# A change to a kernel

A Trainium2 kernel in Tile. Each change is traced through the code before it is run; then its result is given, and at the end why.

## The inputs

From the reference program:

~~~python
D_MODEL = 1024
BATCH = 1
SEQ = 256
DEPTH = 1
ATTN_HEADS = 8
ATTN_WIDTH = D_MODEL // 2
ATTN_HEAD_DIM = ATTN_WIDTH // ATTN_HEADS
MLSTM_HEADS = 4
MLSTM_WIDTH = D_MODEL - ATTN_WIDTH
MLSTM_HEAD_DIM = MLSTM_WIDTH // MLSTM_HEADS
IN_COLS = 3 * ATTN_WIDTH + 2 * MLSTM_WIDTH
CONV_WIDTH = 4
MLSTM_CHUNK = 64
MOBA_BLOCK = 256
MOBA_TOPK = 3
MOBA_QCHUNK = 32
D_FF = ((8 * D_MODEL // 3 + 127) // 128) * 128
N_MOD = 9
EPS = 1e-6
kernel_name = 'hymba_moba_mlstm_macaron_adaln'
_first_inputs = setup_inputs
_narrow_inputs = setup_inputs
~~~

The reference program's inputs, by name, type and shape:

~~~text
x: float32 [1, 256, 1024]
c: float32 [1, 1024]
w_ada: float32 [1, 1024, 9216]
b_ada: float32 [1, 9216]
ffn1_norm: float32 [1, 1024]
ffn1_w_gate: float32 [1, 1024, 2816]
ffn1_w_up: float32 [1, 1024, 2816]
ffn1_w_down: float32 [1, 2816, 1024]
mix_norm: float32 [1, 1024]
w_in: float32 [1, 1024, 2560]
conv_w: float32 [1, 4, 512]
conv_b: float32 [1, 512]
w_q_m: float32 [1, 4, 128, 128]
w_k_m: float32 [1, 4, 128, 128]
w_v_m: float32 [1, 4, 128, 128]
w_if: float32 [1, 1536, 8]
b_if: float32 [1, 8]
mlstm_norm: float32 [1, 512]
mlstm_skip: float32 [1, 512]
attn_norm: float32 [1, 512]
w_out: float32 [1, 1024, 1024]
ffn2_norm: float32 [1, 1024]
ffn2_w_gate: float32 [1, 1024, 2816]
ffn2_w_up: float32 [1, 1024, 2816]
ffn2_w_down: float32 [1, 2816, 1024]
final_norm: float32 [1024]
~~~

## The kernel

This version passes the check below. Parts that the changes do not touch are left out, as marked.

~~~python
from contextlib import ExitStack
import numpy as np
import concourse.bass as bass
import concourse.tile as tile
from concourse import mybir
from concourse._compat import with_exitstack
from concourse.masks import make_identity
F32 = mybir.dt.float32
F32R = mybir.dt.float32r
BF16 = mybir.dt.bfloat16
AF = mybir.ActivationFunctionType
ALU = mybir.AluOpType
AX = mybir.AxisListType
P = 128
T = 256
D = 1024
ND = 8
NF = 22
NFA = (8, 0, 3)
W = T + 2
NH = 4
AH = 8
EPS = 1e-6
# ... lines 24 to 31 left out
C_MN = 124
C_SK = 128
C_AN = 132
C_BIF = 136
NSM = 137
@with_exitstack
def layer(ctx: ExitStack, tc: tile.TileContext, i, out: bass.AP):
    nc = tc.nc
    act, dve, pool, pe, sp = nc.scalar, nc.vector, nc.gpsimd, nc.tensor, nc.sync
    cst = ctx.enter_context(tc.tile_pool(name="cst", bufs=1))
    wp = ctx.enter_context(tc.tile_pool(name="wp", bufs=1))
    tmp = ctx.enter_context(tc.tile_pool(name="tmp", bufs=3))
    psp = ctx.enter_context(tc.tile_pool(name="psp", bufs=1, space=bass.MemoryType.PSUM))
    cnt = [0]
# ... lines 46 to 52 stand in the diff
        return tmp.tile([P, T], dt, tag=tag, name=nm(tag), bufs=bufs)
    def as32(ap):
        return ap.bitcast(F32)
    def const(shape, dt, name):
        return cst.tile(shape, dt, tag=name, name=name)
    def dma(out, in_):
        return tc.keep_in_program_order(sp.dma_start(out, in_))
    def tables(name):
        tc.keep_in_program_order(act.preload_act_table_set(name))
    c_row = wp.tile([1, D], F32, tag="ada", name="c_row", bufs=3)
    x_sb = const([P, ND, T], F32, "x")
    sm = const([P, NSM], F32, "sm")
    dma(c_row, i["c"])
    dma(x_sb[:, 0:4], i["x"][:, 0:4])
    dma(x_sb[:, 4:8], i["x"][:, 4:8])
    dma(sm, i["small"])
    eps_t = const([P, 1], F32, "eps")
    dve.memset(eps_t, EPS)
    tables("natural_log_exp_and_others")
# ... lines 72 to 75 left out
    ident = const([P, P], F32, "ident")
    make_identity(nc, ident)
    pw = bank("a")
    for _ in range(5):
        pe.matmul(pw[:, 0:P], ident, ident, start=True, stop=True)
    c_bc = const([P, D], F32, "c_bc")
    for k in range(2):
        pc = bank("m")
        pe.matmul(pc, ones_1, c_row[:, k * 512:(k + 1) * 512], start=True, stop=True)
        act.activation(c_bc[:, k * 512:(k + 1) * 512], pc, AF.Copy)
# ... lines 86 to 91 left out
    maskt = const([P, T], F32, "maskt")
    pool.memset(maskt, 0.0)
    pool.affine_select(out=maskt, in_=maskt, compare_op=ALU.is_ge, fill=NEG, base=0,
                       pattern=[[1, T]], channel_multiplier=-1)
    ohc = const([P, NH, NH], F32, "ohc")
    pool.memset(ohc, 0.0)
    for h in range(NH):
        pool.memset(ohc[:, h, h:h + 1], 1.0)
    oh32 = const([36, NH, P], F32, "oh32")
    pool.memset(oh32, 0.0)
    for base in (0, 32):
        pool.affine_select(out=oh32, in_=oh32, compare_op=ALU.not_equal, fill=1.0, base=base,
                           pattern=[[1, NH], [0, P]], channel_multiplier=-1)
# ... lines 105 to 128 stand in the diff
        return hi[:, b0:b0 + n], lo[:, b0:b0 + n]
    def mm3(ps, w, b0, xh, xl, start, stop):
        hi, lo = part(w, b0, P)
        pe.matmul(ps, hi, xh, start=start, stop=False, skip_group_check=True)
        pe.matmul(ps, lo, xh, start=False, stop=False, skip_group_check=True)
        pe.matmul(ps, hi, xl, start=False, stop=stop, skip_group_check=True)
    mod = const([P, 72], F32, "mod")
    b1 = const([P, 72], F32, "b1")
    dve.tensor_scalar(b1, sm[:, 0:72], 1.0, None, ALU.add)
    gs = [const([P, ND], F32, f"gs{k}") for k in range(3)]
    sh = [const([P, ND], F32, f"sh{k}") for k in range(3)]
    gt = [const([P, ND], F32, f"gt{k}") for k in range(3)]
    NCOL = [C_N1, C_N2, C_N3]
    def ada(col, on_pool=False):
        t = wp.tile([P, D], F32, tag="ada", name=nm("ada"), bufs=3)
        dma(t, i["ada"][col])
        if on_pool:
            pr = wp.tile([P, D], F32, tag="prod", name=nm("prod"), bufs=1)
            pool.tensor_tensor(pr, t, c_bc, ALU.mult)
            junk = wp.tile([P, D], BF16, tag="junk2", name=nm("junk"), bufs=1)
            act.activation(junk, pr, AF.Copy, accum_out=mod[:, col:col + 1])
        else:
            junk = wp.tile([P, D], BF16, tag="junk", name=nm("junk"), bufs=1)
            dve.scalar_tensor_tensor(junk, t, 1.0, c_bc, ALU.mult, ALU.mult,
                                     accum_out=mod[:, col:col + 1])
    def ada_norm_fin(k, a, b):
        s0 = 24 * k
        dve.tensor_tensor(sh[k][:, a:b], mod[:, s0 + a:s0 + b], sm[:, s0 + a:s0 + b], ALU.add)
        t = tmp.tile([P, ND], F32, tag="fin", name=nm("fin"), bufs=2)
        dve.tensor_tensor(t[:, a:b], mod[:, s0 + 8 + a:s0 + 8 + b], b1[:, s0 + 8 + a:s0 + 8 + b], ALU.add)
        dve.tensor_tensor(gs[k][:, a:b], t[:, a:b], sm[:, NCOL[k] + a:NCOL[k] + b], ALU.mult)
    def ada_gate_fin(k):
        s0 = 24 * k + 16
        dve.tensor_tensor(gt[k], mod[:, s0:s0 + 8], b1[:, s0:s0 + 8], ALU.add)
        if k != 1:
            dve.tensor_scalar(gt[k], gt[k], 0.5, None, ALU.mult)
    def norm_jobs(k, on_pool=False):
        r = [lambda c=c: ada(24 * k + c, on_pool or c % 2) for c in range(16)]
        return r + [lambda: ada_norm_fin(k, 0, 8)]
    def gate_jobs(k, on_pool=False):
        r = [lambda c=c: ada(24 * k + 16 + c, on_pool or c % 2) for c in range(8)]
        return r + [lambda: ada_gate_fin(k)]
    def newton(r0, v, shape, tag):
        q = tmp.tile(shape, F32, tag="nw" + tag, name=nm("nw"), bufs=1)
        dve.scalar_tensor_tensor(q, r0, -0.5, r0, ALU.mult, ALU.mult)
        dve.tensor_tensor(q, q, v, ALU.mult)
        dve.scalar_tensor_tensor(r0, q, 1.5, r0, ALU.add, ALU.mult)
    def rstd_of(parts, scale=1.0, tag="m", pre=True):
        ps = bank(tag)[:, 0:T]
        for n, s in enumerate(parts):
            pe.matmul(ps, ones_m, s, start=(n == 0), stop=(n == len(parts) - 1))
        v = t256("rv", bufs=1)
        dve.tensor_scalar(v, ps, scale, EPS, ALU.mult, ALU.add)
        r = t256("rr", bufs=2)
        l = t256("rl", bufs=1)
        if pre:
            tables("natural_log_exp_and_others")
        act.activation(l, ps, AF.Ln, bias=eps_t, scale=scale)
        act.activation(r, l, AF.Exp, scale=-0.5)
        newton(r, v, [P, T], "x")
        return r
    hh = const([P, ND, W], F32R, "hh")
    hl = const([P, ND, W], F32R, "hl")
    def norm_h(k, d, r):
        t = t256("ht")
        dve.scalar_tensor_tensor(t, x_sb[:, d], gs[k][:, d:d + 1], r, ALU.mult, ALU.mult)
        act.activation(hh[:, d, 0:T], t, AF.Identity, bias=sh[k][:, d:d + 1])
        dve.scalar_tensor_tensor(hl[:, d, 0:T], t, sh[k][:, d:d + 1], as32(hh[:, d, 0:T]), ALU.add, ALU.subtract)
    def pre_h(k, d):
        act.activation(hh[:, d, 0:T], x_sb[:, d], AF.Copy, scale=gs[k][:, d:d + 1])
        dve.scalar_tensor_tensor(hl[:, d, 0:T], x_sb[:, d], gs[k][:, d:d + 1], as32(hh[:, d, 0:T]),
                                 ALU.mult, ALU.subtract)
    def pre_shift(k):
        for c in range(2):
            act.activation(hh[:, :, T + c], sh[k], AF.Copy)
            dve.tensor_tensor(hl[:, :, T + c], sh[k], as32(hh[:, :, T + c]), ALU.subtract)
    def hilo(hi, lo, src):
        act.activation(hi, src, AF.Copy)
        dve.tensor_tensor(lo, src, as32(hi), ALU.subtract)
    acc = const([P, T], F32, "acc")
    def add_sq(d, eng):
        s = t256("sq", bufs=3)
        act.activation(s, x_sb[:, d], AF.Square)
        if d == 0:
            eng.tensor_copy(acc, s)
        elif d < ND - 1:
            eng.tensor_tensor(acc, acc, s, ALU.add)
        return s
    def residual(d, ps, g, k):
        dve.scalar_tensor_tensor(x_sb[:, d], ps, g[:, d:d + 1], x_sb[:, d], ALU.mult, ALU.add)
        if k is None:
            s = add_sq(d, pool)
            pool.tensor_scalar(fin_u[0][:, d], x_sb[:, d], sm[:, C_NF + d:C_NF + d + 1], None, ALU.mult)
            return s
        if d == ND - 1:
# ... lines 224 to 230 left out
    def finish(gh, gl, ft, g, u):
        s = t256("sl")
        act.activation(s, g, AF.Silu)
        m = t256("gm")
        dve.tensor_tensor(m, s, u, ALU.mult)
        hilo(gh[:, ft], gl[:, ft], m)
    def finish_pre(gh, gl, ft, g, u, r):
        c = tmp.tile([P, 1], F32, tag="col", name=nm("col"), bufs=3)
        act.activation(c, g[:, T:T + 1], AF.Copy)
        t = t256("ht")
        dve.tensor_tensor(t, r, g[:, 0:T], ALU.mult)
        s = t256("sl")
        act.activation(s, t, AF.Silu, bias=c)
        t2 = t256("ht")
        dve.tensor_tensor(t2, r, u[:, 0:T], ALU.mult)
# ... lines 246 to 268 stand in the diff
                            mm3(ps[ft][:, g * T:(g + 1) * T], w, b0, hh[:, d, 0:T], hl[:, d, 0:T],
# ... lines 270 to 290 stand in the diff
                pb = bank(ring[ft % 8])
                for d in range(ND):
                    for g in range(2):
                        b0 = (d * 2 + g) * P
# ... lines 295 to 300 stand in the diff
            for d in range(ND):
                pd = bank(ring[d % 8])
# ... lines 303 to 310 stand in the diff
    nxt_sq = [None]
    def sider(jobs, n):
        def side():
            for _ in range(n):
                if jobs:
                    jobs.pop(0)()
        return side
    sqs = []
    for d in range(ND):
        s = t256("sq", bufs=3) if d % 2 else t256("gm")
        if d % 2:
            dve.tensor_tensor(s, x_sb[:, d], x_sb[:, d], ALU.mult)
        else:
# ... lines 324 to 340 stand in the diff
                sp.dma_start(out[:, d - 1:d + 1], u[:, d - 1:d + 1])
# ... lines 342 to 401 stand in the diff
        dve.tensor_tensor(t, r, px[h][:, 0:T], ALU.mult)
        act.activation(xm[:, h, 3:T + 3], t, AF.Identity, bias=col)
        cv = t256("gm")
        cw = C_CW + h * 4
        act.activation(cv, xm[:, h, 0:T], AF.Identity, bias=sm[:, C_CB + h:C_CB + h + 1], scale=sm[:, cw:cw + 1])
# ... lines 407 to 525 stand in the diff
            pe.matmul(ps[e][:, T:384], ident_b, maskq, start=False, stop=True, skip_group_check=True)
        mx = tmp.tile([P, 4], F32, tag="mx", name=nm("mx"), bufs=2)
        for e in range(2):
# ... lines 529 to 535 stand in the diff
            act.activation(pr[:, e, 0:P], ps[e][:, 0:P], AF.Exp, bias=mx[:, e:e + 1], scale=sc,
                           accum_out=su[:, e:e + 1])
            act.activation(pr[:, e, P:384], ps[e][:, P:384], AF.Exp, bias=mx[:, 2 + e:3 + e], scale=sc,
                           accum_out=su[:, 2 + e:3 + e])
        dve.reciprocal(ri, su)
# ... lines 541 to 549 stand in the diff
            for s in range(2):
                ss = slice(s * P, (s + 1) * P)
                o = pb[:, s * T:(s + 1) * T]
# ... lines 553 to 635 stand in the diff
                mm3(po[d // 2][:, (d % 2) * T:(d % 2 + 1) * T], w, (k2 * 8 + d) * P, mh[:, k, 0:T], ml[:, k, 0:T],
                    start=(n == 0 and k2 == 0 and d % 2 == 0), stop=(n == 3 and k2 == 1))
    side(99)
    L["pre_shift"](2)
    for d in range(8):
        nxt_sq[0] = residual(d, po[d // 2][:, (d % 2) * T:(d % 2 + 1) * T], L["gt"][1], 2)
def _pack(a):
    f = np.float32
    def c(x):
        return np.ascontiguousarray(x)
    def cols(v):
        return v.reshape(-1, P).T
    r = {}
    r["x"] = c(a["x"][0].T.reshape(ND, P, T).transpose(1, 0, 2))
    r["c"] = c(a["c"].reshape(1, D))
    r["ada"] = c(a["w_ada"][0].T.reshape(72, P, D))
    sm = np.zeros((P, NSM), f)
    sm[:, 0:72] = cols(a["b_ada"][0])
    sm[:, C_N1:C_N1 + 8] = cols(a["ffn1_norm"][0])
    sm[:, C_N2:C_N2 + 8] = cols(a["mix_norm"][0])
    sm[:, C_N3:C_N3 + 8] = cols(a["ffn2_norm"][0])
    sm[:, C_NF:C_NF + 8] = cols(a["final_norm"])
    sm[:, C_CW:C_CW + 16] = a["conv_w"][0].reshape(4, NH, P).transpose(2, 1, 0).reshape(P, 16)
    sm[:, C_CB:C_CB + 4] = cols(a["conv_b"][0])
    sm[:, C_MN:C_MN + 4] = cols(a["mlstm_norm"][0])
    sm[:, C_SK:C_SK + 4] = cols(a["mlstm_skip"][0])
    sm[:, C_AN:C_AN + 4] = cols(a["attn_norm"][0])
    sm[0:4, C_BIF] = a["b_if"][0][0:4]
    sm[32:36, C_BIF] = a["b_if"][0][4:8]
    r["small"] = sm
    for n, k, nfa, per in (("1", "ffn1", NFA[0], 1), ("2", "ffn2", NFA[2], 2)):
        gu = np.stack([a[f"{k}_w_gate"][0], a[f"{k}_w_up"][0]])
        gu = gu.reshape(2, ND, P, NF, P)
        ga = gu[:, :, :, :nfa].transpose(1, 2, 3, 0, 4).reshape(ND // per, per, P, nfa * 2 * P)
        r["guA" + n] = c(ga.transpose(0, 2, 1, 3).reshape(ND // per, P, -1))
        r["guB" + n] = c(gu[:, :, :, nfa:].transpose(3, 2, 1, 0, 4).reshape(NF - nfa, P, 2048))
        dn = a[f"{k}_w_down"][0].reshape(NF, P, ND, P).transpose(2, 0, 1, 3)
        r["dn" + n] = c(dn.reshape(11, 16, P, P).transpose(0, 2, 1, 3).reshape(11, P, 2048))
    wi = a["w_in"][0].reshape(ND, P, 20, P)
    def kouter(w):
        return c(w.reshape(2, 4, P, 512).transpose(0, 2, 1, 3).reshape(2, P, 2048))
    r["wqk"] = c(np.stack([wi[:, :, 0:4], wi[:, :, 4:8]]).transpose(3, 2, 1, 0, 4).reshape(4, P, 2048))
    r["wv"] = c(wi[:, :, 8:12].reshape(ND, P, 2, T).transpose(2, 1, 0, 3).reshape(2, P, 2048))
    r["wxm"] = kouter(wi[:, :, 12:16])
    r["wz"] = c(wi[:, :, 16:20].reshape(ND, P, 2, 2, P).transpose(2, 1, 0, 3, 4).reshape(2, P, 2048))
# ... lines 681 to 688 stand in the diff
    wif[:, :, 32:36] = w[:, :, 4:8]
    r["wif"] = wif
    return r
def kernel(**inputs):
    import concourse.bacc as bacc
    from concourse.bass_utils import run_bass_kernel_spmd
    arrays = _pack({k: np.asarray(v) for k, v in inputs.items()})
    nc = bacc.Bacc("TRN2", target_bir_lowering=False, num_devices=1)
    ins = {k: nc.dram_tensor("in_" + k, v.shape, mybir.dt.from_np(v.dtype), kind="ExternalInput").ap()
           for k, v in arrays.items()}
    out = nc.dram_tensor("out", (P, ND, T), F32, kind="ExternalOutput").ap()
    with tile.TileContext(nc) as tc:
# ... lines 701 to 703 left out
    return np.ascontiguousarray(o.transpose(2, 1, 0).reshape(1, T, D))
TC={'schedule_with_timeline_sim':True}
~~~

## The check

Each version is built for the chip and then run in the instruction-level simulator with its race detector on. The run must end, and the outputs must be finite and agree with the reference within bounds. A version can fail by a data race, a semaphore race, a deadlock, NaN or inf, wrong values, a read of memory that it has not written, or a refusal by the build. The simulator fills memory that was never written with NaN and refuses most reads of bytes that still belong to an earlier tile. Tile gives a tile its slot at its first write; tiles of one tag take their slots in the order in which the code first writes them, while other ready work may be reordered; a deadlock over slots is found when the kernel is built.

## Change 1, to the kernel above

~~~diff
--- before.py
+++ after.py
@@ -46,7 +46,7 @@
     def nm(s):
         cnt[0] += 1
         return f"{s}_{cnt[0]}"
-    BANKS = {"b": 2, "m": 3, "a": 3}
+    BANKS = {"b": 2, "m": 2, "a": 4}
     def bank(tag):
         return psp.tile([P, 512], F32, tag=tag, name=nm("ps" + tag), bufs=BANKS[tag])
     def t256(tag="t", dt=F32, bufs=2):
@@ -105,24 +105,48 @@
     ohr = const([36, NH, P], F32R, "ohr")
     dve.tensor_copy(ohr, oh32)
     SP = 1024
-    def load(src, cuts=1):
-        n = src.shape[-1]
-        raw = wp.tile([P, 2048], F32, tag="raw", name=nm("raw"), bufs=4)
-        for k in range(cuts):
-            dma(raw[:, k * n // cuts:(k + 1) * n // cuts], src[:, k * n // cuts:(k + 1) * n // cuts])
-        return raw[:, 0:n]
-    def split(raw):
-        parts = []
-        n = raw.shape[-1]
-        for b in range(0, n, SP):
-            m = min(SP, n - b)
-            hi = wp.tile([P, SP], F32R, tag="whi", name=nm("whi"), bufs=5)
-            lo = wp.tile([P, SP], F32R, tag="wlo", name=nm("wlo"), bufs=5)
-            src = raw[:, b:b + m]
-            act.activation(hi[:, 0:m], src, AF.Copy)
-            dve.tensor_tensor(lo[:, 0:m], src, as32(hi[:, 0:m]), ALU.subtract)
-            parts.append((hi, lo))
-        return parts
+    chunks = [i["guA1"][d] for d in range(ND)]
+    chunks += [i["guB1"][n] for n in range(NF - NFA[0])]
+    chunks += [i["dn1"][n] for n in range(11)]
+    chunks += [i["wxm"][n] for n in range(2)] + [i["wz"][n] for n in range(2)]
+    chunks += [i["wqk"][0], i["wqk"][1], i["wv"][0], i["wqk"][2], i["wqk"][3], i["wv"][1]]
+    chunks += [i["wout"][n] for n in (2, 3, 0, 1)]
+    chunks += [i["guA2"][n] for n in range(4)]
+    chunks += [i["guB2"][n] for n in range(NF - NFA[2])]
+    chunks += [i["dn2"][n] for n in range(11)]
+    raws, parts, used = [], [], [0]
+    def raw_tile():
+        return wp.tile([P, 2048], F32, tag="raw", name=nm("raw"), bufs=4)
+    def load_to(n):
+        while len(raws) <= min(n, len(chunks) - 1):
+            src = chunks[len(raws)]
+            n1 = src.shape[-1]
+            raw = raw_tile()[:, 0:n1]
+            cuts = 1 if raws else 2
+            for k in range(cuts):
+                sl = slice(k * n1 // cuts, (k + 1) * n1 // cuts)
+                dma(raw[:, sl], src[:, sl])
+            raws.append(raw)
+    def split_to(n):
+        while len(parts) <= min(n, len(chunks) - 1):
+            raw = raws[len(parts)]
+            n1 = raw.shape[-1]
+            w = []
+            for b in range(0, n1, SP):
+                m = min(SP, n1 - b)
+                hi = wp.tile([P, SP], F32R, tag="whi", name=nm("whi"), bufs=5)
+                lo = wp.tile([P, SP], F32R, tag="wlo", name=nm("wlo"), bufs=5)
+                src = raw[:, b:b + m]
+                act.activation(hi[:, 0:m], src, AF.Copy)
+                dve.tensor_tensor(lo[:, 0:m], src, as32(hi[:, 0:m]), ALU.subtract)
+                w.append((hi, lo))
+            parts.append(w)
+    def weights(ahead=3):
+        n = used[0]
+        used[0] += 1
+        load_to(n + ahead)
+        split_to(n + 1)
+        return parts[n]
     def part(w, b0, n):
         hi, lo = w[b0 // SP]
         b0 %= SP
@@ -246,23 +270,29 @@
         m = t256("gm")
         dve.scalar_tensor_tensor(m, t2, u[:, T:T + 1], s, ALU.add, ALU.mult)
         hilo(gh[:, ft], gl[:, ft], m)
-    ring = ["b", "m", "a", "b", "m", "a", "m", "a"]
-    def ffn(k, src, side, nxt):
-        guA, guB, dn = src
+    ring = ["b", "m", "a", "a", "b", "m", "a", "a"]
+    def ffn(k, side, nxt):
         nfa = NFA[k]
         with tc.tile_pool(name=f"g{k}", bufs=1) as gp:
             gh = gp.tile([P, NF, T], F32R, name=f"gh{k}")
             gl = gp.tile([P, NF, T], F32R, name=f"gl{k}")
             if k == 0:
-                ps = [bank(t) for t in ring]
-                r = r1
-                for d in range(ND):
+                def prep(d):
                     ada(d, d > 0)
                     ada(8 + d)
-                    raw = load(guA[d], 2 if d == 0 else 1)
+                    load_to(d)
                     ada_norm_fin(0, d, d + 1)
-                    norm_h(k, d, r)
-                    w = split(raw)
+                    norm_h(k, d, r1)
+                    split_to(d)
+                ps = [bank(t) for t in ring]
+                prep(0)
+                for d in range(ND):
+                    if d + 1 < ND:
+                        prep(d + 1)
+                        w = parts[d]
+                        used[0] += 1
+                    else:
+                        w = weights(1)
                     for ft in range(nfa):
                         for g in range(2):
                             b0 = (ft * 2 + g) * P
@@ -270,21 +300,22 @@
                                 start=(d == 0 and g == 0), stop=(d == ND - 1))
                 late = [lambda ft=ft: finish(gh, gl, ft, ps[ft][:, 0:T], ps[ft][:, T:2 * T]) for ft in range(nfa)]
             else:
-                ps = [bank(t) for t in ("a", "a", "a", "m", "b", "b")]
+                ps = [bank(t) for t in ("a", "a", "a", "a", "b", "b")]
                 for d in range(ND):
                     if d % 2 == 0:
-                        w = split(load(guA[d // 2]))
+                        w = weights()
                     for n in range(6):
                         mm3(ps[n][:, 0:W], w, (d % 2 * 6 + n) * P, hh[:, d], hl[:, d],
                             start=(d == 0), stop=(d == ND - 1))
-                r = rstd_of([acc, nxt_sq[0]])
+                    if d == 1:
+                        r = rstd_of([acc, nxt_sq[0]])
                 for d in range(ND):
                     norm_h(k, d, r)
                 late = [lambda ft=ft: finish_pre(gh, gl, ft, ps[2 * ft], ps[2 * ft + 1], r) for ft in range(nfa)]
             for ft in range(nfa, NF):
                 if late:
                     late.pop(0)()
-                w = split(load(guB[ft - nfa]))
+                w = weights()
                 if late:
                     late.pop(0)()
                 side()
@@ -295,6 +326,7 @@
                         mm3(pb[:, g * T:(g + 1) * T], w, b0, hh[:, d, 0:T], hl[:, d, 0:T],
                             start=(d == 0 and g == 0), stop=(d == ND - 1))
                 finish(gh, gl, ft, pb[:, 0:T], pb[:, T:2 * T])
+            tables("natural_log_exp_and_others")
             if nxt is not None:
                 pre_shift(nxt)
             w = None
@@ -303,8 +335,8 @@
                 for ft in range(NF):
                     b = d * NF + ft
                     if b % 16 == 0:
+                        w = weights()
                         side()
-                        w = split(load(dn[b // 16]))
                     mm3(pd[:, 0:T], w, (b % 16) * P, gh[:, ft], gl[:, ft],
                         start=(ft == 0), stop=(ft == NF - 1))
                 nxt_sq[0] = residual(d, pd[:, 0:T], gt[k], nxt)
@@ -324,17 +356,26 @@
             act.activation(s, x_sb[:, d], AF.Square)
         sqs.append(s)
     r1 = rstd_of(sqs, pre=False)
-    jobs = gate_jobs(0) + norm_jobs(1) + gate_jobs(1)
-    ffn(0, (i["guA1"], i["guB1"], i["dn1"]), sider(jobs, 2), 1)
-    while jobs:
-        jobs.pop(0)()
+    jobs = norm_jobs(1) + gate_jobs(0) + gate_jobs(1) + norm_jobs(2)
+    ffn(0, sider(jobs, 2), 1)
+    px = [bank(t) for t in ("b", "b", "a", "a")]
+    for c in range(2):
+        w = weights()
+        for d4 in range(4):
+            d = c * 4 + d4
+            for h in range(NH):
+                mm3(px[h][:, 0:W], w, d4 * 512 + h * P, hh[:, d], hl[:, d], start=(d == 0), stop=(d == 7))
+            if d == 1:
+                r = rstd_of([acc, nxt_sq[0]], tag="a", pre=False)
+    for d in range(ND):
+        norm_h(1, d, r)
     with tc.tile_pool(name="mix", bufs=1) as mp:
         mixer(tc, nc, i, mp, locals())
     with tc.tile_pool(name="fin", bufs=1) as fp:
         u = fin_u[0] = fp.tile([P, ND, T], F32, name="u_out")
         jobs = gate_jobs(2)
-        ffn(2, (i["guA2"], i["guB2"], i["dn2"]), sider(jobs, 1), None)
-        r = rstd_of([acc, nxt_sq[0]])
+        ffn(2, sider(jobs, 1), None)
+        r = rstd_of([acc, nxt_sq[0]], pre=False)
         for d in range(ND):
             (pool if d in (2, 5) else dve).tensor_tensor(u[:, d], u[:, d], r, ALU.mult)
             if d % 2 == 1:
@@ -342,60 +383,65 @@
 def mixer(tc, nc, i, mp, L):
     act, dve, pool, pe, sp = nc.scalar, nc.vector, nc.gpsimd, nc.tensor, nc.sync
     nm, bank, t256, as32, dma = L["nm"], L["bank"], L["t256"], L["as32"], L["dma"]
-    load, split, part, mm3, hilo = L["load"], L["split"], L["part"], L["mm3"], L["hilo"]
+    weights, part, mm3, hilo = L["weights"], L["part"], L["mm3"], L["hilo"]
     sm, hh, hl, tmp, eps_t = L["sm"], L["hh"], L["hl"], L["tmp"], L["eps_t"]
-    norm_h, residual, newton, rstd_of = L["norm_h"], L["residual"], L["newton"], L["rstd_of"]
+    residual, newton, rstd_of, tables = L["residual"], L["newton"], L["rstd_of"], L["tables"]
     ident, ident_b, maskq, maskt, ohc, ohr = (L[k] for k in ("ident", "ident_b", "maskq", "maskt", "ohc", "ohr"))
-    acc, nxt_sq = L["acc"], L["nxt_sq"]
-    def mt(shape, name, dt=F32, tag=None, bufs=1):
-        return mp.tile(shape, dt, name=nm(name), tag=tag or name, bufs=bufs)
-    raws = [load(i["wxm"][c]) for c in range(2)]
-    wT = mt([P, 12, P], "wT", tag="B")
-    dma(wT, i["wmT"])
-    wv = mt([P, NH, P], "wv")
-    dma(wv, i["wv_m"])
-    wif = mt([P, 12, 40], "wif")
-    dma(wif, i["wif"])
-    r = rstd_of([acc, nxt_sq[0]])
-    px = [bank(t) for t in ("b", "b", "a", "a")]
-    for c in range(2):
-        w = split(raws[c])
-        for d4 in range(4):
-            d = c * 4 + d4
-            for h in range(NH):
-                mm3(px[h][:, 0:W], w, d4 * 512 + h * P, hh[:, d], hl[:, d], start=(d == 0), stop=(d == 7))
-    for d in range(ND):
-        norm_h(1, d, r)
-    jobs = L["norm_jobs"](2, True)
+    nxt_sq, r, px, acc2 = L["nxt_sq"], L["r"], L["px"], L["acc"]
+    jobs = L["jobs"]
     def side(n):
         for _ in range(n):
             if jobs:
                 jobs.pop(0)()
-    pg = bank("m")
-    for h in range(NH):
-        pe.matmul(pg[:, h * 40:(h + 1) * 40], wT[:, h], wif[:, h * 3], start=(h == 0), stop=False,
-                  skip_group_check=True)
-        pe.matmul(pg[:, h * 40:(h + 1) * 40], wT[:, 4 + h], wif[:, h * 3 + 1], start=False, stop=True,
-                  skip_group_check=True)
-        pe.matmul(pg[:, 160 + h * 40:160 + (h + 1) * 40], wT[:, 8 + h], wif[:, h * 3 + 2], start=False,
-                  stop=True, skip_group_check=True)
-    wg = mt([P, 8, 40], "wg")
-    act.activation(wg, pg[:, 0:320], AF.Copy)
-    pqk = bank("m")
-    for h in range(NH):
-        pe.matmul(pqk[:, h * P:(h + 1) * P], wT[:, h], wT[:, 4 + h], start=(h == 0), stop=(h == NH - 1),
-                  skip_group_check=True)
-    wqk = mt([P, NH, P], "wqk")
-    act.activation(wqk, pqk, AF.Copy, scale=float(P) ** -0.5)
-    vmean = mt([P, NH], "vmean")
-    dve.tensor_reduce(vmean, wv, AX.X, ALU.add)
-    dve.tensor_scalar(vmean, vmean, 1.0 / P, None, ALU.mult)
-    for h in range(NH):
-        dve.tensor_scalar(wv[:, h], wv[:, h], vmean[:, h:h + 1], None, ALU.subtract)
+    def mt(shape, name, dt=F32, tag=None, bufs=1):
+        return mp.tile(shape, dt, name=nm(name), tag=tag or name, bufs=bufs)
+    def pairs(dst, fn):
+        w = weights()
+        pb = bank("b")
+        for d in range(8):
+            for g in range(2):
+                b0 = (d * 2 + g) * P
+                mm3(pb[:, g * T:(g + 1) * T], w, b0, hh[:, d, 0:T], hl[:, d, 0:T],
+                    start=(d == 0 and g == 0), stop=(d == 7))
+            if d == 3:
+                yield
+        for g in range(2):
+            act.activation(dst[g], pb[:, g * T:(g + 1) * T], fn)
+        yield
+    wTv = L["raw_tile"]()
+    dma(wTv, i["wm"])
+    wT = wTv[:, 0:1536].rearrange("p (n e) -> p n e", e=P)
+    wv0 = wTv[:, 1536:2048].rearrange("p (n e) -> p n e", e=P)
+    wif = tmp.tile([P, 12, 40], F32, tag="wif", name="wif", bufs=1)
+    dma(wif, i["wif"])
+    wfold = mt([P, 1344], "wfold", tag="cn")
+    wg = wfold[:, 0:320].rearrange("p (n c) -> p n c", c=40)
+    wqk = wfold[:, 320:832].rearrange("p (n c) -> p n c", c=P)
+    wv = wfold[:, 832:1344].rearrange("p (n c) -> p n c", c=P)
+    def fold():
+        pg = bank("m")
+        for h in range(NH):
+            pe.matmul(pg[:, h * 40:(h + 1) * 40], wT[:, h], wif[:, h * 3], start=(h == 0), stop=False,
+                      skip_group_check=True)
+            pe.matmul(pg[:, h * 40:(h + 1) * 40], wT[:, 4 + h], wif[:, h * 3 + 1], start=False, stop=True,
+                      skip_group_check=True)
+            pe.matmul(pg[:, 160 + h * 40:160 + (h + 1) * 40], wT[:, 8 + h], wif[:, h * 3 + 2], start=False,
+                      stop=True, skip_group_check=True)
+        act.activation(wfold[:, 0:320], pg[:, 0:320], AF.Copy)
+        pqk = bank("m")
+        for h in range(NH):
+            pe.matmul(pqk[:, h * P:(h + 1) * P], wT[:, h], wT[:, 4 + h], start=(h == 0), stop=(h == NH - 1),
+                      skip_group_check=True)
+        act.activation(wfold[:, 320:832], pqk, AF.Copy, scale=float(P) ** -0.5)
+        vmean = mt([P, NH], "vmean")
+        dve.tensor_reduce(vmean, wv0, AX.X, ALU.add)
+        dve.tensor_scalar(vmean, vmean, 1.0 / P, None, ALU.mult)
+        for h in range(NH):
+            dve.tensor_scalar(wv[:, h], wv0[:, h], vmean[:, h:h + 1], None, ALU.subtract)
     xm = mt([P, NH, T + 3], "xm", tag="A")
     dve.memset(xm[:, :, 0:3], 0.0)
     xc = mt([P, NH, T], "xc")
-    for h in range(NH):
+    def conv(h):
         col = tmp.tile([P, 1], F32, tag="col", name=nm("col"), bufs=3)
         act.activation(col, px[h][:, T:T + 1], AF.Copy)
         t = t256("ht")
@@ -407,119 +453,144 @@
         for k in range(1, 4):
             dve.scalar_tensor_tensor(cv, xm[:, h, k:k + T], sm[:, cw + k:cw + k + 1], cv, ALU.mult, ALU.add)
         act.activation(xc[:, h], cv, AF.Silu)
-    pgt = bank("m")
-    for h in range(NH):
-        pe.matmul(pgt[0:40, 0:T], wg[:, 4 + h], xm[:, h, 3:T + 3], start=(h == 0), stop=False,
-                  skip_group_check=True)
-        pe.matmul(pgt[0:40, 0:T], wg[:, h], xc[:, h], start=False, stop=(h == NH - 1), skip_group_check=True)
-    gi = mt([NH, T], "gi", tag="R0")
-    gf = mt([NH, T], "gf", tag="R1")
-    act.activation(gf, pgt[32:36, 0:T], AF.Identity, bias=sm[32:36, C_BIF:C_BIF + 1])
-    act.activation(gi, pgt[0:4, 0:T], AF.Identity, bias=sm[0:4, C_BIF:C_BIF + 1])
-    ee = mt([NH, T], "ee", tag="R2")
-    dve.scalar_tensor_tensor(ee, gf, -1.0, gf, ALU.mult, ALU.min)
-    act.activation(ee, ee, AF.Exp)
-    u1 = mt([NH, T], "u1", tag="R3")
-    dve.tensor_scalar(u1, ee, 1.0, None, ALU.add)
-    lg = mt([NH, T], "lg", tag="R4")
-    act.activation(lg, u1, AF.Ln)
-    dve.scalar_tensor_tensor(u1, u1, -1.0, ee, ALU.add, ALU.subtract)
-    dve.tensor_tensor(lg, lg, u1, ALU.subtract)
-    dve.scalar_tensor_tensor(gf, gf, 0.0, lg, ALU.min, ALU.subtract)
-    F = mt([NH, T], "F", tag="R2")
-    dve.tensor_tensor_scan(F, gf, gf, 0.0, ALU.add, ALU.bypass)
-    na = mt([NH, T], "na", tag="R3")
-    dve.tensor_tensor(na, F, gi, ALU.subtract)
-    nM = mt([NH, T], "nM", tag="R4")
-    dve.tensor_tensor_scan(nM, na, na, 0.0, ALU.min, ALU.bypass)
-    em = mt([NH, T], "em", tag="R1")
-    dve.tensor_tensor(em, nM, F, ALU.subtract)
-    act.activation(em, em, AF.Exp)
+    vm = mt([P, 2, NH, P], "vm")
+    def m_values():
+        for s in range(2):
+            pv = bank("m")
+            for h in range(NH):
+                pe.matmul(pv[:, h * P:(h + 1) * P], xm[:, h, 3 + s * P:3 + (s + 1) * P], wv[:, h],
+                          start=(h == 0), stop=(h == NH - 1), skip_group_check=True)
+            act.activation(vm[:, s], pv, AF.Copy)
+    qk = mt([P, NH, T], "qk")
+    def m_queries():
+        for h2 in range(2):
+            pq = bank("m")
+            for h in (2 * h2, 2 * h2 + 1):
+                pe.matmul(pq[:, h % 2 * T:(h % 2 + 1) * T], wqk[:, h], xc[:, h], start=(h % 2 == 0), stop=True,
+                          skip_group_check=True)
+            act.activation(qk[:, 2 * h2:2 * h2 + 2], pq, AF.Copy)
     rows = mt([36, T], "rows", F32R)
     dve.tensor_scalar(rows, maskt[0:36], 0.0, None, ALU.mult)
     def spread(src):
         act.activation(rows[0:4], src, AF.Copy)
         dve.tensor_tensor(rows[32:36], src, as32(rows[0:4]), ALU.subtract)
-    pa = bank("m")
-    for s in range(2):
-        pe.matmul(pa[:, s * 4:s * 4 + 4], na[:, s * P:(s + 1) * P], ident[0:4, 0:4], start=(s == 0), stop=(s == 1),
+    st = {}
+    def gates():
+        pgt = bank("m")
+        for h in range(NH):
+            pe.matmul(pgt[0:40, 0:T], wg[:, 4 + h], xm[:, h, 3:T + 3], start=(h == 0), stop=False,
+                      skip_group_check=True)
+            pe.matmul(pgt[0:40, 0:T], wg[:, h], xc[:, h], start=False, stop=(h == NH - 1), skip_group_check=True)
+        gi = mt([NH, T], "gi", tag="R0")
+        gf = mt([NH, T], "gf", tag="R1")
+        act.activation(gf, pgt[32:36, 0:T], AF.Identity, bias=sm[32:36, C_BIF:C_BIF + 1])
+        tables("natural_log_exp_and_others")
+        act.activation(gi, pgt[0:4, 0:T], AF.Identity, bias=sm[0:4, C_BIF:C_BIF + 1])
+        ee = mt([NH, T], "ee", tag="R2")
+        dve.scalar_tensor_tensor(ee, gf, -1.0, gf, ALU.mult, ALU.min)
+        act.activation(ee, ee, AF.Exp)
+        u1 = mt([NH, T], "u1", tag="R3")
+        dve.tensor_scalar(u1, ee, 1.0, None, ALU.add)
+        lg = mt([NH, T], "lg", tag="R4")
+        act.activation(lg, u1, AF.Ln)
+        dve.scalar_tensor_tensor(u1, u1, -1.0, ee, ALU.add, ALU.subtract)
+        dve.scalar_tensor_tensor(gf, gf, 0.0, u1, ALU.min, ALU.add)
+        dve.tensor_tensor(gf, gf, lg, ALU.subtract)
+        F = mt([NH, T], "F", tag="R2")
+        dve.tensor_tensor_scan(F, gf, gf, 0.0, ALU.add, ALU.bypass)
+        na = st["na"] = mt([NH, T], "na", tag="R3")
+        dve.tensor_tensor(na, F, gi, ALU.subtract)
+        nM = mt([NH, T], "nM", tag="R4")
+        dve.tensor_tensor_scan(nM, na, na, 0.0, ALU.min, ALU.bypass)
+        spread(nM)
+        em = st["em"] = mt([NH, T], "em", tag="R1")
+        dve.tensor_tensor(em, nM, F, ALU.subtract)
+        act.activation(em, em, AF.Exp)
+    nac = mt([P, 8], "nac")
+    wE = [mt([P, 384], f"wE{h}") for h in range(NH)]
+    def decays():
+        na = st["na"]
+        pa = bank("m")
+        for s in range(2):
+            pe.matmul(pa[:, s * 4:s * 4 + 4], na[:, s * P:(s + 1) * P], ident[0:4, 0:4], start=(s == 0),
+                      stop=(s == 1), skip_group_check=True)
+        dve.tensor_copy(nac, pa[:, 0:8])
+        for h2 in range(2):
+            pM = bank("m")
+            for h in (2 * h2, 2 * h2 + 1):
+                pe.matmul(pM[:, h % 2 * T:(h % 2 + 1) * T], ohr[:, h], rows, start=(h % 2 == 0), stop=True,
+                          skip_group_check=True)
+            for h in (2 * h2, 2 * h2 + 1):
+                for s in range(2):
+                    n = T - s * P
+                    dve.scalar_tensor_tensor(wE[h][:, s * T:s * T + n],
+                                             pM[:, h % 2 * T + s * P:(h % 2 + 1) * T],
+                                             nac[:, s * 4 + h:s * 4 + h + 1], maskt[:, 0:n], ALU.subtract, ALU.min)
+                act.activation(wE[h], wE[h], AF.Exp)
+    cn = mt([P, NH, T], "cn")
+    def m_scores(h):
+        pS = bank("m")
+        pe.matmul(pS[:, 0:T], xc[:, h, 0:P], qk[:, h], start=True, stop=False, skip_group_check=True)
+        pe.matmul(pS[:, T:384], xc[:, h, P:T], qk[:, h, P:T], start=False, stop=True, skip_group_check=True)
+        dve.tensor_tensor(wE[h], wE[h], pS[:, 0:384], ALU.mult)
+    def m_sums(h):
+        if h == 0:
+            st["prow"] = bank("a")
+        prow = st["prow"]
+        pn = bank("m")
+        pe.matmul(pn[:, 0:T], vm[:, 0, h], wE[h][:, 0:T], start=True, stop=False, skip_group_check=True)
+        pe.matmul(pn[:, P:T], vm[:, 1, h], wE[h][:, T:384], start=False, stop=True, skip_group_check=True)
+        pe.matmul(prow[0:4, 0:T], ohc[:, h], wE[h][:, 0:T], start=(h == 0), stop=False, skip_group_check=True)
+        pe.matmul(prow[0:4, P:T], ohc[:, h], wE[h][:, T:384], start=False, stop=(h == NH - 1),
                   skip_group_check=True)
-    nac = mt([P, 8], "nac")
-    dve.tensor_copy(nac, pa[:, 0:8])
-    spread(nM)
-    vm = mt([P, 2, NH, P], "vm")
-    for s in range(2):
-        pv = bank("m")
-        for h in range(NH):
-            pe.matmul(pv[:, h * P:(h + 1) * P], xm[:, h, 3 + s * P:3 + (s + 1) * P], wv[:, h],
-                      start=(h == 0), stop=(h == NH - 1), skip_group_check=True)
-        act.activation(vm[:, s], pv, AF.Copy)
-    prow = bank("m")
-    cn = mt([P, NH, T], "cn")
-    for h in range(NH):
-        pq = bank("m")
-        pe.matmul(pq[:, 0:T], wqk[:, h], xc[:, h], start=True, stop=False, skip_group_check=True)
-        pe.matmul(pq[:, T:2 * T], ohr[:, h], rows, start=False, stop=True, skip_group_check=True)
-        qk = t256("qk")
-        act.activation(qk, pq[:, 0:T], AF.Copy)
-        wE = mt([P, 384], "wE", bufs=2)
-        for s in range(2):
-            n = T - s * P
-            dve.scalar_tensor_tensor(wE[:, s * T:s * T + n], pq[:, T + s * P:2 * T], nac[:, s * 4 + h:s * 4 + h + 1],
-                                     maskt[:, 0:n], ALU.subtract, ALU.min)
-        act.activation(wE, wE, AF.Exp)
-        pS = bank("m")
-        pe.matmul(pS[:, 0:T], xc[:, h, 0:P], qk, start=True, stop=False, skip_group_check=True)
-        pe.matmul(pS[:, T:384], xc[:, h, P:T], qk[:, P:T], start=False, stop=True, skip_group_check=True)
-        dve.tensor_tensor(wE, wE, pS[:, 0:384], ALU.mult)
-        pn = bank("m")
-        pe.matmul(pn[:, 0:T], vm[:, 0, h], wE[:, 0:T], start=True, stop=False, skip_group_check=True)
-        pe.matmul(pn[:, P:T], vm[:, 1, h], wE[:, T:384], start=False, stop=True, skip_group_check=True)
-        pe.matmul(prow[0:4, 0:T], ohc[:, h], wE[:, 0:T], start=(h == 0), stop=False, skip_group_check=True)
-        pe.matmul(prow[0:4, P:T], ohc[:, h], wE[:, T:384], start=False, stop=(h == NH - 1), skip_group_check=True)
         act.activation(cn[:, h], pn[:, 0:T], AF.Copy)
-        s = t256("sq", bufs=3)
-        act.activation(s, pn[:, 0:T], AF.Square)
-        pe.matmul(prow[0:4, T:2 * T], ohc[:, h], s, start=False, stop=(h == NH - 1), skip_group_check=True)
-    dd = mt([NH, T], "dd", tag="R2")
-    dve.tensor_copy(dd, prow[0:4, 0:T])
-    dve.scalar_tensor_tensor(dd, dd, -1.0, dd, ALU.mult, ALU.max)
-    dve.tensor_tensor(dd, dd, em, ALU.max)
-    rd = mt([NH, T], "rd", tag="R0")
-    dve.reciprocal(rd, dd)
-    vv = mt([NH, T], "vv", tag="R2")
-    dve.scalar_tensor_tensor(vv, prow[0:4, T:2 * T], 1.0 / P, rd, ALU.mult, ALU.mult)
-    dve.tensor_tensor(vv, vv, rd, ALU.mult)
-    dve.tensor_scalar(vv, vv, EPS, None, ALU.add)
-    rs = mt([NH, T], "rs", tag="R1")
-    act.activation(rs, vv, AF.Ln)
-    act.activation(rs, rs, AF.Exp, scale=-0.5)
-    newton(rs, vv, [NH, T], "r")
-    dve.tensor_tensor(rs, rs, rd, ALU.mult)
-    spread(rs)
+        s = st["sq", h] = t256("sq", bufs=3)
+        act.activation(s, cn[:, h], AF.Square)
+    def m_vars(h):
+        pe.matmul(st["prow"][0:4, T:2 * T], ohc[:, h], st["sq", h], start=False, stop=(h == NH - 1),
+                  skip_group_check=True)
+    def m_factors():
+        prow, em = st["prow"], st["em"]
+        dd = mt([NH, T], "dd", tag="R2")
+        dve.tensor_copy(dd, prow[0:4, 0:T])
+        dve.scalar_tensor_tensor(dd, dd, -1.0, dd, ALU.mult, ALU.max)
+        dve.tensor_tensor(dd, dd, em, ALU.max)
+        rd = mt([NH, T], "rd", tag="R0")
+        dve.reciprocal(rd, dd)
+        vv = mt([NH, T], "vv", tag="R2")
+        dve.scalar_tensor_tensor(vv, prow[0:4, T:2 * T], 1.0 / P, rd, ALU.mult, ALU.mult)
+        dve.tensor_tensor(vv, vv, rd, ALU.mult)
+        dve.tensor_scalar(vv, vv, EPS, None, ALU.add)
+        rs = mt([NH, T], "rs", tag="R1")
+        act.activation(rs, vv, AF.Ln)
+        act.activation(rs, rs, AF.Exp, scale=-0.5)
+        newton(rs, vv, [NH, T], "r")
+        dve.tensor_tensor(rs, rs, rd, ALU.mult)
+        spread(rs)
+    mh, ml = hh, hl
+    zs = mt([P, NH, T], "zs")
+    def m_out(h):
+        t1 = t256("ht")
+        dve.scalar_tensor_tensor(t1, cn[:, h], sm[:, C_MN + h:C_MN + h + 1], zs[:, h], ALU.mult, ALU.mult)
+        t2 = t256("gm")
+        dve.scalar_tensor_tensor(t2, xc[:, h], sm[:, C_SK + h:C_SK + h + 1], zs[:, h], ALU.mult, ALU.mult)
+        pb = bank("m")
+        pe.matmul(pb[:, 0:T], ohr[:, h], rows, start=True, stop=True)
+        dve.tensor_tensor(t1, t1, pb[:, 0:T], ALU.mult)
+        dve.tensor_tensor(t1, t1, t2, ALU.add)
+        hilo(mh[:, 4 + h, 0:T], ml[:, 4 + h, 0:T], t1)
     sc = 64 ** -0.5
-    qa = mt([P, 4, T], "qa", tag="B")
+    qa = mt([P, 4, T], "qa")
     ka = mt([P, 4, T], "ka")
     va = mt([P, 2, 512], "va")
     oa = mt([P, 4, T + 3], "oa", tag="A")
-    prs = {}
-    def qk_pair(j):
-        w = split(load(i["wqk"][j]))
-        pb = bank("b")
-        for d in range(8):
-            for g in range(2):
-                b0 = (d * 2 + g) * P
-                mm3(pb[:, g * T:(g + 1) * T], w, b0, hh[:, d, 0:T], hl[:, d, 0:T],
-                    start=(d == 0 and g == 0), stop=(d == 7))
-        act.activation(qa[:, j], pb[:, 0:T], AF.Copy)
-        act.activation(ka[:, j], pb[:, T:2 * T], AF.Copy)
     def scores(j):
         ps = [bank("a"), bank("a")]
         for e in range(2):
-            rows = slice(e * 64, e * 64 + 64)
-            pe.matmul(ps[e][:, 0:P], qa[rows, j, 0:P], ka[rows, j, 0:P], start=True, stop=False,
+            rw = slice(e * 64, e * 64 + 64)
+            pe.matmul(ps[e][:, 0:P], qa[rw, j, 0:P], ka[rw, j, 0:P], start=True, stop=False,
                       skip_group_check=True)
-            pe.matmul(ps[e][:, P:384], qa[rows, j, P:T], ka[rows, j], start=False, stop=False,
+            pe.matmul(ps[e][:, P:384], qa[rw, j, P:T], ka[rw, j], start=False, stop=False,
                       skip_group_check=True)
         for e in range(2):
             pe.matmul(ps[e][:, 0:P], ident_b, maskq, start=False, stop=True, skip_group_check=True)
@@ -529,7 +600,7 @@
             dve.tensor_reduce(mx[:, e:e + 1], ps[e][:, 0:P], AX.X, ALU.max, negate=True)
             dve.tensor_reduce(mx[:, 2 + e:3 + e], ps[e][:, P:384], AX.X, ALU.max, negate=True)
         dve.tensor_scalar(mx, mx, sc, None, ALU.mult)
-        pr = mt([P, 2, 384], "pr", bufs=2)
+        pr = st["pr", j] = mt([P, 2, 384], "pr", bufs=2)
         su = tmp.tile([P, 4], F32, tag="su", name=nm("su"), bufs=2)
         ri = tmp.tile([P, 4], F32, tag="ri", name=nm("ri"), bufs=2)
         for e in range(2):
@@ -541,9 +612,8 @@
         for e in range(2):
             dve.tensor_scalar(pr[:, e, 0:P], pr[:, e, 0:P], ri[:, e:e + 1], None, ALU.mult)
             dve.tensor_scalar(pr[:, e, P:384], pr[:, e, P:384], ri[:, 2 + e:3 + e], None, ALU.mult)
-        prs[j] = pr
     def values(c):
-        w = split(load(i["wv"][c]))
+        w = weights()
         pb = bank("b")
         for d in range(8):
             hi, lo = part(w, d * T, T)
@@ -553,83 +623,99 @@
                 pe.matmul(o, hh[:, d, ss], hi, start=(d == 0 and s == 0), stop=False, skip_group_check=True)
                 pe.matmul(o, hh[:, d, ss], lo, start=False, stop=False, skip_group_check=True)
                 pe.matmul(o, hl[:, d, ss], hi, start=False, stop=(d == 7), skip_group_check=True)
+            if d == 3:
+                yield
         act.activation(va[:, :, c * T:(c + 1) * T], pb.rearrange("p (s c) -> p s c", s=2), AF.Copy)
-    def weigh(j):
-        pr = prs[j]
-        po = bank("b")
+        yield
+    def turn(j):
         for e in range(2):
-            h = j * 2 + e
-            rows = slice(e * 64, e * 64 + 64)
             pt = bank("a")
             for b in range(3):
-                pe.transpose(pt[:, b * P:(b + 1) * P], pr[:, e, b * P:(b + 1) * P], ident)
-            pT = mt([P, 384], "pT", bufs=2)
+                pe.transpose(pt[:, b * P:(b + 1) * P], st["pr", j][:, e, b * P:(b + 1) * P], ident)
+            pT = st["pT", e] = mt([P, 384], "pT", bufs=2)
             act.activation(pT, pt[:, 0:384], AF.Copy)
-            vs = slice(h * 64, h * 64 + 64)
-            pe.matmul(po[rows, 0:T], va[:, 0, vs], pT[:, 0:T], start=True, stop=False, skip_group_check=True)
-            pe.matmul(po[rows, P:T], va[:, 1, vs], pT[:, T:384], start=False, stop=True, skip_group_check=True)
+    def weigh(j):
+        po = bank("a")
+        for e in range(2):
+            pT = st["pT", e]
+            rw = slice(e * 64, e * 64 + 64)
+            vs = slice(j * P + e * 64, j * P + e * 64 + 64)
+            pe.matmul(po[rw, 0:T], va[:, 0, vs], pT[:, 0:T], start=True, stop=False, skip_group_check=True)
+            pe.matmul(po[rw, P:T], va[:, 1, vs], pT[:, T:384], start=False, stop=True, skip_group_check=True)
         act.activation(oa[:, j, 0:T], po[:, 0:T], AF.Copy)
-    zs = mt([P, NH, T], "zs")
-    def z_pair(j):
-        w = split(load(i["wz"][j]))
-        pb = bank("b")
-        for d in range(8):
-            for g in range(2):
-                b0 = (d * 2 + g) * P
-                mm3(pb[:, g * T:(g + 1) * T], w, b0, hh[:, d, 0:T], hl[:, d, 0:T],
-                    start=(d == 0 and g == 0), stop=(d == 7))
-        act.activation(zs[:, 2 * j:2 * j + 2], pb, AF.Silu)
-    qk_pair(0)
-    side(2)
-    scores(0)
-    qk_pair(1)
-    side(2)
-    scores(1)
-    values(0)
-    side(2)
-    weigh(0)
-    qk_pair(2)
-    side(2)
-    scores(2)
-    values(1)
-    side(2)
-    weigh(1)
-    qk_pair(3)
-    side(2)
-    scores(3)
-    z_pair(0)
-    side(2)
-    weigh(2)
-    z_pair(1)
-    side(9)
-    weigh(3)
-    mh, ml = hh, hl
-    for h in range(NH):
-        t1 = t256("ht")
-        dve.scalar_tensor_tensor(t1, cn[:, h], sm[:, C_MN + h:C_MN + h + 1], zs[:, h], ALU.mult, ALU.mult)
-        t2 = t256("gm")
-        dve.scalar_tensor_tensor(t2, xc[:, h], sm[:, C_SK + h:C_SK + h + 1], zs[:, h], ALU.mult, ALU.mult)
-        pb = bank("m")
-        pe.matmul(pb[:, 0:T], ohr[:, h], rows, start=True, stop=True)
-        dve.tensor_tensor(t1, t1, pb[:, 0:T], ALU.mult)
-        dve.tensor_tensor(t1, t1, t2, ALU.add)
-        hilo(mh[:, 4 + h, 0:T], ml[:, 4 + h, 0:T], t1)
-    acc2 = mt([P, T], "acc2")
-    for j in range(4):
-        s = t256("sq", bufs=3)
+        s = st["osq"] = t256("sq", bufs=3)
         act.activation(s, oa[:, j, 0:T], AF.Square)
         if j == 0:
             pool.tensor_copy(acc2, s)
         elif j < 3:
             pool.tensor_tensor(acc2, acc2, s, ALU.add)
-    r2 = rstd_of([acc2, s], 2.0, "a")
-    for j in range(4):
-        t1 = t256("ht")
-        dve.scalar_tensor_tensor(t1, oa[:, j, 0:T], sm[:, C_AN + j:C_AN + j + 1], r2, ALU.mult, ALU.mult)
-        hilo(mh[:, j, 0:T], ml[:, j, 0:T], t1)
+    def a_out():
+        r2 = rstd_of([acc2, st["osq"]], 2.0, "a", pre=False)
+        for j in range(4):
+            t1 = t256("ht")
+            dve.scalar_tensor_tensor(t1, oa[:, j, 0:T], sm[:, C_AN + j:C_AN + j + 1], r2, ALU.mult, ALU.mult)
+            hilo(mh[:, j, 0:T], ml[:, j, 0:T], t1)
+    g = [pairs([zs[:, 2 * j], zs[:, 2 * j + 1]], AF.Silu) for j in range(2)]
+    for h in range(NH):
+        next(g[h // 2])
+        conv(h)
+        if h == 1:
+            fold()
+    m_values()
+    gates()
+    m_queries()
+    g = pairs([qa[:, 0], ka[:, 0]], AF.Copy)
+    next(g)
+    next(g)
+    side(2)
+    g = pairs([qa[:, 1], ka[:, 1]], AF.Copy)
+    next(g)
+    scores(0)
+    decays()
+    next(g)
+    g = values(0)
+    m_scores(0)
+    next(g)
+    scores(1)
+    m_sums(0)
+    m_scores(1)
+    next(g)
+    turn(0)
+    m_sums(1)
+    g = pairs([qa[:, 2], ka[:, 2]], AF.Copy)
+    next(g)
+    weigh(0)
+    m_scores(2)
+    m_vars(0)
+    next(g)
+    turn(1)
+    m_sums(2)
+    m_scores(3)
+    m_vars(1)
+    g = pairs([qa[:, 3], ka[:, 3]], AF.Copy)
+    next(g)
+    weigh(1)
+    scores(2)
+    m_sums(3)
+    m_vars(2)
+    next(g)
+    g = values(1)
+    m_vars(3)
+    m_factors()
+    next(g)
+    scores(3)
+    turn(2)
+    next(g)
+    for h in range(NH):
+        m_out(h)
+    weigh(2)
+    turn(3)
     po = [bank(t) for t in ("b", "b", "m", "m")]
     for n, c in enumerate((2, 3, 0, 1)):
-        w = split(load(i["wout"][c]))
+        if n == 1:
+            weigh(3)
+            a_out()
+        w = weights()
         for k2 in range(2):
             k = c * 2 + k2
             for d in range(8):
@@ -681,8 +767,7 @@
     r["wout"] = c(a["w_out"][0].reshape(4, 2, P, D).transpose(0, 2, 1, 3).reshape(4, P, 2048))
     q, k, v = a["w_q_m"][0], a["w_k_m"][0], a["w_v_m"][0]
     wm = np.concatenate([q.transpose(0, 2, 1), k.transpose(0, 2, 1), v.transpose(0, 2, 1)])
-    r["wmT"] = c(wm.transpose(1, 0, 2))
-    r["wv_m"] = c(v.transpose(1, 0, 2))
+    r["wm"] = c(np.concatenate([wm, v]).transpose(1, 0, 2).reshape(P, 2048))
     wif = np.zeros((P, 12, 40), f)
     w = a["w_if"][0].reshape(12, P, 8).transpose(1, 0, 2)
     wif[:, :, 0:4] = w[:, :, 0:4]
~~~

### Trace

1. Hunks in order.
   - `BANKS`: m 3→2, a 3→4.
   - `load`/`split` become a `chunks` list with `load_to`, `split_to`, `weights` (tags raw 4, whi/wlo 5).
   - `ring` and `ffn`: `prep` runs one d ahead; the k=2 `ps` uses a×4, b×2; rstd moves to d==1; a table preload is added.
   - `layer`: one `jobs` list; `px` and norm 1 move here.
   - `mixer`: wm goes into a raw slot; `wfold` shares tag cn; the stages become functions and generators; acc2 is acc.
   - `_pack`: wm replaces wmT and wv_m.

2. Chunk order. Counts are guA1 8 (0–7), guB1 14 (8–21), dn1 11 (22–32), wxm 33–34, wz 35–36, then wqk0, wqk1, wv0, wqk2, wqk3, wv1 at 37–42, wout (2,3,0,1) 43–46, guA2 4, guB2 19, dn2 11. In `ffn(0)`, trips d=0..6 add 1 to `used` and d=7 calls `weights(1)` with n=7, so guB starts at n=8. The mixer consumes zs pair 0, pair 1, qa0, qa1, values(0), qa2, qa3, values(1), then `(2, 3, 0, 1)`. The order agrees at each place.

3. Do raw slots run out? `weights` at n loads to n+3 and splits to n+1. At n=8 it loads 9, 10 and 11; chunk 8 was split by `weights(1)`, and 4–7 before it, so slots are free. At n=34 it loads 37 and splits 35. `dma(wTv, i["wm"])` then takes the slot of 34, already split. At n=35, load 38 takes 35's slot and split 36 follows. At n=36, load 39 takes 36's slot. `fold()` is the last reader of wT and wv0, and no load before it needs that slot. Each load waits only on earlier work.

4. whi/wlo, five tiles each. Chunk n holds two and n+1 needs two, so one comes from n-1. The matmuls of n-1 stand before `weights()` of n in the code: every generator receives its second `next` before another generator starts. `prep(d+1)` likewise needs only the tiles of d-1. No cycle forms.

5. PSUM in `ffn(0)`: ring b,m,a,a,b,m,a,a totals b 2, m 2, a 4, eight banks. ft=8 wants b after `late` pops finish 0 and 1, releasing ps[0]; ft=10 wants a after 2 and 3. For k=2, ft=3 wants a after finish_pre 0 and 1 released ps[0..3]; ft=4 wants b after the third. The d==1 rstd uses m, which `ps` does not hold. For px, tag a holds two, and rstd tag a takes a third.

6. Suspicion: the first `next(g[0])` writes `pb = bank("b")` while px[0] and px[1] hold both b banks, and `conv(0)`, which frees px[0], is later in code. Is this a slot deadlock? The reads that free it are `act.activation(col, px[h][:, T:T + 1], AF.Copy)` and `dve.tensor_tensor(t, r, px[h][:, 0:T], ALU.mult)`. They need r, px[0], col and ht, none made from pb. They run on ACT and DVE, and ready work may pass a blocked matmul. Split 36 ahead of them needs only the px matmuls, and the queued DMAs wait on earlier splits. Nothing conv(0) needs waits for pb, so no cycle. The second pair comes after conv(1).

7. Other a holds: prow stays from `m_sums(0)` to `m_factors`, leaving three. Scores take two, released by the exponentials; turn and weigh take one at a time. With m, each bank is evacuated inside its own function. No hold spans a need.

8. Shared tags. `cn` and `wfold` share one slot, 5376 B. wg is last read in `gates`, wqk in `m_queries`, wv in `m_values`; cn is first written in `m_sums(0)`, later than all. oa takes xm's slot in `weigh(0)`, after conv, m_values and gates. R2 passes ee→F→dd→vv; em reads F before dd, and the reciprocal reads dd before vv. R3 passes u1→na after `gf` has read u1; R1 passes em→rs after dd's max.

9. Retained tiles. sq has three slots: s0, s1, osq0, then s2 after `m_vars(0)`; osq1 and s3 follow `m_vars(1)`, and m_vars(2) and (3) come later with slots free. pT has two: each `weigh(j)` precedes `turn(j+1)`. pr has two: scores(2) follows turn(1), and scores(3) comes with only pr2 live.

10. Data before use. Jobs are 17+9+9+17=52; 14 guB sides run 28, so norm 1 and gate 0 are complete before `pre_shift(1)` and the residual. All 25 sides run 50; the mixer's `side(2)` finishes norm 2. qa, ka and va halves are completed before each scores and weigh that read them: values(1) ends before weigh(2). mh rows 4–7 are written after values(1) has read hh; rows 0–3 by `a_out` before c=0 is used. acc is reread in `a_out` before the residual at d=0 overwrites it.

11. Arithmetic. The gf rewrite gives min(gf,0)+(u1-1-ee)-lg, equal to the old form. In `m_queries`, the first matmul of each bank has start, which clears the bank's bits; the second has disjoint columns and overwrites, as the Trainium skill's PSUM page states for groups sharing a bank. prow has start only at h=0, and `m_vars(0)` writes columns T:2T later. m_vars needs cn and its square, evacuated from another bank; the start matmul is earlier on the same bank, and Tile keeps bank-level dependencies.

12. Packing and space. `np.concatenate([wm, v])` is 16×128×128, transposed to P×2048; columns 0:1536 are wT and 1536:2048 are wv0. mix changes by -2048 (B/qa) -2048 -1920 -1280 -2048 -1024 +1280 +3072 +4096 = -1920 B; tmp loses 2048 (qk) and gains 1920 (wif). No growth.

13. Names. `raw_tile`, `weights`, `tables`, `r`, `px`, `jobs`, `acc` exist in `locals()` at the call. Pool operands are SBUF only. r sits in one rr slot while a_out takes r1's.

14. Forecast: no fault found. The riskiest access is the first z pair's pb against px[0] and px[1]; it is closed by conv(0) depending on nothing from pb. A pass is expected.

Verdict before the run: it passes the check (chance of passing: 82 in 100).

### Result

The version passed the check.

## Why change 1 passed

A near version deadlocked:

~~~text
DeadlockException: Deadlock detected!
Tile psm_660_3917 (needed by I-3918, InstMatmult from kernel.py::203) is waiting for a slot of tag 'm' of pool 'psp' (bufs=2); all of that tag's slots are held by psm_651_3849, psm_652_3850.
Tile whi_682_4068 (needed by I-4070, InstActivation from kernel.py::140) is waiting for a slot of tag 'whi' of pool 'wp' (bufs=5); all of that tag's slots are held by whi_670_3948, whi_672_3952, whi_675_4006, whi_677_4010, whi_680_4064.
If the tiles on a line above must be live at the same time, raise bufs= for their tag or give some of them another tag.
  line 785, in kernel: with tile.TileContext(nc) as tc:
~~~

From that version to this one:

~~~diff
--- before.py
+++ after.py
@@ -367,5 +367,5 @@
                 mm3(px[h][:, 0:W], w, d4 * 512 + h * P, hh[:, d], hl[:, d], start=(d == 0), stop=(d == 7))
             if d == 1:
-                r = rstd_of([acc, nxt_sq[0]], pre=False)
+                r = rstd_of([acc, nxt_sq[0]], tag="a", pre=False)
     for d in range(ND):
         norm_h(1, d, r)
@@ -651,5 +651,5 @@
             pool.tensor_tensor(acc2, acc2, s, ALU.add)
     def a_out():
-        r2 = rstd_of([acc2, st["osq"]], 2.0, "m", pre=False)
+        r2 = rstd_of([acc2, st["osq"]], 2.0, "a", pre=False)
         for j in range(4):
             t1 = t256("ht")
~~~

The place that could most easily have broken is `a_out()`, called at `n == 1` inside the `wout` loop. By then `po = [bank(t) for t in ("b", "b", "m", "m")]` has had its first writes at `n = 0`, so `po` holds both slots of `m` and both of `b`. It keeps them until the residuals after the loop.

`a_out` must still get one bank for `rstd_of`, because the passes for c = 0 and c = 1 read the rows `mh[:, 0..3]` that it writes. The line `r2 = rstd_of([acc2, st["osq"]], 2.0, "a", pre=False)` draws from `a`. That tag has four slots, and by then `prow`, `scores`, `turn` and `weigh` release theirs through work that does not depend on `po` finishing.

The near version passed `"m"` there. Its message shows `psm_660_3917` waiting for `m` (bufs=2), held by `psm_651_3849` and `psm_652_3850`. Counting the `nm` calls makes those two po[2] and po[3], and 660 the bank of `a_out`. The `whi` line follows from it: the count gives the held tiles to chunks 45, 46 and half of 47, and chunk 45 (c = 0) waits for `mh`.

The rule is in the message: a tile waits while all slots of its tag are held. Here the holders need the waiter's result. The build stopped there, so no program reached a chip.

The trace in hindsight. The forecast was right, but its reasons missed the main risk. Step 6 tests the first z pair against `px`, and the pass bears out that no cycle forms there. Step 7 is false: "With m, each bank is evacuated inside its own function." `po` takes two `m` banks and holds them over four `wout` chunks, through `a_out`. "No hold spans a need" is right only because `a_out` asks for `a`; the trace never says which tag `a_out` draws on. Step 14 therefore names the wrong riskiest place. The result settles the slot questions of steps 3, 4, 5 and 9. The byte sum in step 12 recounts to -1920. Step 11 rests the order of the `prow` matmuls on "Tile keeps bank-level dependencies"; between two TensorE matmuls on one bank of one tile, as here, that dependency is queue order only: they stay in the order of the code, with no wait.

To carry over. When a change moves work that needs a PSUM bank inside a loop whose accumulators stay open, list the tags those accumulators hold and check that the moved work draws on another tag, or finds a free slot in the same one, if the accumulation or the release of those banks needs its result.
